# A change to a kernel

A Trainium2 kernel in Tile. Each change is traced through the code before it is run; then its result is given, and at the end why.

## The inputs

From the reference program:

~~~python
D_MODEL = 1024
BATCH = 1
SEQ = 1024
DEPTH = 2
CTX_LEN = 256
GRID_W = 64
BLOCK = 128
WINDOW = 128
ROPE_BASE = 10000.0
NORM_EPS = 1e-6
NEG_INF = -1e30
F32 = jnp.float32
MIX_W = D_MODEL
RW_HEAD = 64
RW_W = MIX_W // 4
RW_HEADS = RW_W // RW_HEAD
RW_DECAY_LORA = 32
RW_ICLR_LORA = 32
RW_GATE_LORA = 64
RW_GN_EPS = 64e-5
DF_W = MIX_W // 4
DF_HEADS = 4
DF_V = DF_W // DF_HEADS
DF_QK = DF_V // 2
GQ_W = MIX_W - RW_W - DF_W
GQ_HEAD = 64
GQ_HEADS = GQ_W // GQ_HEAD
GQ_KV = 2
GQ_GROUP = GQ_HEADS // GQ_KV
D_FF = ((8 * D_MODEL // 3 + 127) // 128) * 128
IN_SIZES = (RW_W, RW_W, RW_W, RW_GATE_LORA, 2 * RW_DECAY_LORA, 2 * RW_ICLR_LORA,
            DF_HEADS * 2 * DF_QK, DF_HEADS * 2 * DF_QK, DF_W,
            GQ_HEADS * GQ_HEAD, GQ_KV * GQ_HEAD, GQ_KV * GQ_HEAD)
IN_W = sum(IN_SIZES)
kernel_name = 'hybrid_rwkv7_diffattn_swa_prefix_dit'
_first_inputs = setup_inputs
_narrow_inputs = setup_inputs
~~~

The reference program's inputs, by name, type and shape:

~~~text
x: float32 [1, 1024, 1024]
c: float32 [1, 1024]
ctx: float32 [1, 256, 1024]
c_ctx: float32 [1024]
ada_w: float32 [2, 1024, 6144]
ada_b: float32 [2, 6144]
norm_g: float32 [2, 4, 1024]
w_in: float32 [2, 1024, 2496]
w_out: float32 [2, 1024, 1024]
rw_conv: float32 [2, 3, 768]
rw_w0: float32 [2, 2, 256]
rw_w_up: float32 [2, 2, 32, 256]
rw_a0: float32 [2, 2, 256]
rw_a_up: float32 [2, 2, 32, 256]
rw_g_up: float32 [2, 64, 256]
rw_k_k: float32 [2, 256]
rw_k_a: float32 [2, 256]
rw_r_k: float32 [2, 4, 64]
rw_ln_g: float32 [2, 256]
rw_ln_b: float32 [2, 256]
df_lambda: float32 [2, 4, 32]
df_norm_g: float32 [2, 64]
gq_sink: float32 [2, 8]
ff_w_gate: float32 [2, 1024, 2816]
ff_w_up: float32 [2, 1024, 2816]
ff_w_down: float32 [2, 2816, 1024]
ff_conv_w: float32 [2, 3, 2816]
ff_conv_b: float32 [2, 2816]
~~~

## The kernel

This version passes the check below. Parts that the changes do not touch are left out, as marked.

~~~python
import math
from contextlib import ExitStack
import numpy as np
import concourse.bass as bass
import concourse.tile as tile
from concourse import mybir
from concourse._compat import with_exitstack
F32 = mybir.dt.float32
F32R = mybir.dt.float32r
BF16 = mybir.dt.bfloat16
I32 = mybir.dt.int32
AF = mybir.ActivationFunctionType
ALU = mybir.AluOpType
AX = mybir.AxisListType
PSUM = bass.MemoryType.PSUM
DRAM = bass.MemoryType.DRAM
D = 1024
T = 1280
NT = 10
NCTX = 2
KD = 8
DFF = 2816
NF = DFF // 128
NEPS = 1e-6
GEPS = 64e-5
CDEC = -0.5 * math.exp(-0.5)
# ... lines 27 to 32 stand in the diff
    out["k_ident"] = np.eye(128, dtype=f)
    s = np.arange(64)
    strict = (s[:, None] < s[None, :]).astype(f)
    incl = (s[:, None] <= s[None, :]).astype(f)
# ... lines 37 to 56 left out
    sg = np.ones((128, 1), f)
# ... lines 58 to 65 left out
    for nm, dim in (("df", 32), ("gq", 64)):
# ... lines 67 to 76 left out
class K:
    def __init__(self, ctx, tc, a, out, stop=None):
# ... lines 79 to 82 left out
        self.dp = ec(tc.tile_pool(name="dram", bufs=1, space=DRAM))
        self.sp = ec(tc.tile_pool(name="small", bufs=1))
        self.uid = 0
        self.banks = {None: ("b", 8)}
    def nm(self, p):
        self.uid += 1
        return f"{p}{self.uid}"
    def al(self, tag, shape, bufs=1, dt=F32, n=None):
        return self.mp.tile(shape, dt, tag=tag, bufs=bufs, name=self.nm(n or tag))
    def sm(self, shape, tag, bufs=2, dt=F32):
        return self.sp.tile(shape, dt, tag=tag, bufs=bufs, name=self.nm(tag))
    def bk(self, n, tag=None):
        tag, bufs = self.banks[tag or n] if (tag or n) in self.banks else self.banks[None]
# ... lines 96 to 103 stand in the diff
        h = self.sm([128, 40], "nh", 4)[:p, :n]
        it = self.sm([128, 40], "ni", 4, I32)[:p, :n]
        t = self.sm([128, 40], "nt", 4)[:p, :n]
        v.tensor_scalar(out=t, in0=ss, scalar1=scale, scalar2=eps, op0=ALU.mult, op1=op1)
        v.tensor_scalar(out=it, in0=t.bitcast(I32), scalar1=1, scalar2=None, op0=ALU.arith_shift_right)
        v.tensor_scalar(out=y.bitcast(I32), in0=it, scalar1=-1.0, scalar2=float(0x5F3759DF), op0=ALU.mult, op1=ALU.add)
        v.tensor_scalar(out=h, in0=t, scalar1=-0.5, scalar2=None, op0=ALU.mult)
        for _ in range(3):
            v.tensor_tensor(out=t, in0=y, in1=y, op=ALU.mult)
            v.tensor_tensor(out=t, in0=t, in1=h, op=ALU.mult)
            v.scalar_tensor_tensor(out=y, in0=t, scalar=1.5, in1=y, op0=ALU.add, op1=ALU.mult)
# ... lines 115 to 124 left out
    def mm3(self, out, lh, ll, rh, rl, first, last):
        mm = self.nc.tensor.matmul
        mm(out, lh, rh, start=first, stop=False)
        mm(out, lh, rl, start=False, stop=False)
        mm(out, ll, rh, start=False, stop=last)
    def consts(self):
# ... lines 131 to 133 left out
        self.scr_mod = [self.dram([2, 6144], f"scr_mod{l}") for l in range(DEPTH)]
        self.scr_raw = self.dram([6, 128, T], "scr_raw")
        self.scr_wa = self.dram([128, T], "scr_wa")
        self.scr_sg = self.dram([64, T], "scr_sg")
# ... lines 138 to 145 stand in the diff
        self.load(r[8:16], a["c_ctx"].rearrange("(k p) -> k p", p=128))
        nc.scalar.activation(t, r, AF.Tanh, scale=0.5)
        nc.vector.tensor_scalar(out=t, in0=t, scalar1=1.0, scalar2=0.5, op0=ALU.add, op1=ALU.mult)
        nc.vector.tensor_tensor(out=t, in0=t, in1=r, op=ALU.mult)
        ps = self.bk("c")
# ... lines 151 to 179 left out
        ps = self.bk("modT")
# ... lines 181 to 199 left out
        ps = self.bk("par")
# ... lines 201 to 211 left out
        self.gmask = c("gmask", [128, 2, 128])
# ... lines 213 to 230 left out
        self.band3 = c("band3", [128, 384], F32R)
# ... lines 232 to 234 left out
        self.identr = c("identr", [128, 128], F32R)
        nc.vector.tensor_copy(self.identr, self.ident)
        self.dng = c("dng", [128, 64])
        self.load(self.dng, a["df_norm_g"][l].partition_broadcast(128))
        self.sink = c("sink", [128, 8])
        self.load(self.sink, a["gq_sink"][l].partition_broadcast(128))
        self.nsink = c("nsink", [128, 8])
# ... lines 242 to 252 left out
        self.nlam = ls[:, 3:4]
# ... lines 254 to 264 left out
        ss = self.sm([128, 4], "nss", 2)
        rs = self.sm([128, 4], "nrs", 2)
# ... lines 267 to 306 left out
    def fm_proj(self, W, o, m, evac, c0=0):
        for t0, n in (((0, 320), (320, 320)) if c0 == 0 else ((c0, 640 - c0),)):
# ... lines 309 to 314 left out
    def rw_proj(self, W, o, j, g, c0=0):
# ... lines 316 to 320 left out
    def rw_lora(self, W, o_gd, o_wd, g, c0=0):
# ... lines 322 to 336 left out
        ps = self.bk("tm")
# ... lines 338 to 345 left out
        pv = ps.rearrange("p (g d) -> p g d", g=g)
        t1 = self.al("ra", [128, 512], 2)
# ... lines 348 to 357 left out
    def attn_proj(self, l, g):
        nc = self.nc
        last = l == DEPTH - 1
        for base, cols in ((0, [(960, 512)]), (512, [(1472, 256), (2240, 256)]), (1024, [(1728, 512)])):
            W = self.wchunk(l, cols)
# ... lines 363 to 378 left out
    def inproj(self, l, src, A, SH):
        last = l == DEPTH - 1
# ... lines 381 to 384 left out
        for g in range(2):
            self.load_hT(src, g, A, SH)
            c0 = 256 if last and g == 0 else 0
            self.attn_proj(l, g)
            W = self.wchunk(l, [(512, 448)])
# ... lines 390 to 392 left out
            W = self.wchunk(l, [(0, 512)])
            for j, cc in ((0, c0), (2, 0), (1, c0), (3, 0)):
                self.rw_proj(W, j * 128, j, g, cc)
    def rw_conv(self, ct, pr, v, last):
# ... lines 397 to 400 left out
        lo, hi = (a if pr < 2 else a - 1), (a + 256 if pr in (0, 4) else a + 257)
        if pr < 2:
            nc.gpsimd.memset(raw[:, :, 0:1], 0.0)
        if pr in (0, 4):
# ... lines 405 to 408 left out
        for i in range(3):
            o = v[:, a:a + 256] if i == 2 else self.al("rk", [128, 256], 4)
            res.append(o)
            if i < j0:
                nc.gpsimd.memset(o, 0.0)
                continue
            w = [self.pt[:, 6 * t + 2 * i + ct:6 * t + 2 * i + ct + 1] for t in range(3)]
            nc.scalar.activation(o, raw[:, i, 1:257], AF.Copy, scale=w[1])
# ... lines 417 to 437 stand in the diff
            wa = self.al("wa", [128, 256], 2)
            self.load(wa, self.scr_wa[:, sl])
            sq = tm1([128, 256], "sq")
            act.activation(sq, k, AF.Square, scale=kkw)
            pk = self.bk("kn")
            for i in range(2):
                mm(pk[:, 2 * i:2 * i + 2], sq[:, i * 128:i * 128 + 128], self.cols[:, 0:2], start=True, stop=True)
            rs = self.sm([128, 4], "kkrs", 2)
# ... lines 446 to 453 left out
            pw = self.bk("wl")
# ... lines 455 to 466 left out
            for d in range(2):
                mm(pa[:, d * 256:d * 256 + 256], self.lora[64:128, d * 256 + ct * 128:d * 256 + ct * 128 + 128], wa[64:128],
                   start=True, stop=True)
                act.activation(ta[:, d], pa[:, d * 256:d * 256 + 256], AF.Tanh, scale=0.5,
                               bias=ph[:, 2 * d + ct:2 * d + ct + 1])
# ... lines 472 to 477 left out
            bs = tm1([128, 256], "bs")
            gp.tensor_tensor(out=bs, in0=kd[:, 0], in1=kd[:, 1], op=ALU.add)
            vv.scalar_tensor_tensor(out=bs, in0=bs, scalar=rkw, in1=r, op0=ALU.mult, op1=ALU.mult)
            bon = self.bk("bon")
            for i in range(2):
                mm(bon[:, 2 * i:2 * i + 2], bs[:, i * 128:i * 128 + 128], self.cols[:, 0:2], start=True, stop=True)
            vv.tensor_copy(st["bon"][:, 4 * pr:4 * pr + 4], bon[:, :4])
            for d in range(2):
                pc = self.bk("cum")
                pcv = pc.rearrange("p (b i t) -> p b i t", b=2, i=2)
                for i in range(2):
                    mm(pcv[:, :, i], thh[:, i, d], self.tri[:, d].rearrange("p (b t) -> p b t", b=2), start=True, stop=False)
                    mm(pcv[:, :, i], thl[:, i, d], self.tri[:, d].rearrange("p (b t) -> p b t", b=2), start=False, stop=True)
                ea = tmp([128, 512], "ea")
# ... lines 492 to 499 stand in the diff
                    gp.tensor_copy(wc[:, 0, 4 * pr:4 * pr + 4], ea[:, 63:256:64])
                else:
                    f = lambda ap: ap[:, ::-1].rearrange("p (c t) -> p c t", c=4)
                    fq = lambda ap: ap.rearrange("p (c t) -> p c t", c=4)[:, ::-1, :]
                    gp.tensor_copy(wc[:, 1, 16 - 4 * pr:20 - 4 * pr], ea[:, 0:256:64][:, ::-1])
                gp.tensor_tensor(out=pq[:, :, 0:64], in0=f(kk), in1=f(ea[:, 256:512]), op=ALU.mult)
                gp.tensor_tensor(out=pq[:, :, 64:128], in0=fq(r), in1=fq(ea[:, 0:256]), op=ALU.mult)
                vv.tensor_tensor(out=kb[:, :, 0:64], in0=f(kd[:, d]), in1=f(eb), op=ALU.mult)
# ... lines 508 to 567 stand in the diff
            for u in range(4):
# ... lines 569 to 585 stand in the diff
            cs = [self.chunk(d, s) for d in range(2)]
            vr = self.al("vr", [128, 64], 2)
            x = 64 * (19 - cs[1])
            nc.gpsimd.tensor_copy(vr, st["v"][:, x:x + 64][:, ::-1])
            for d in range(2):
                nc.tensor.transpose(pb[:, d * 128:d * 128 + 128], st["kb"][d][cs[d] // 4][:, cs[d] % 4], self.ident)
# ... lines 592 to 595 left out
            R = st["R"]
# ... lines 597 to 610 left out
            po = self.bk("ro")
            if s < 19:
# ... lines 613 to 616 left out
                for d in range(2):
                    for h in range(2):
                        hp = slice(64 * h, 64 * h + 64)
# ... lines 620 to 624 left out
                        else:
# ... lines 626 to 628 left out
                            vv.scalar_tensor_tensor(out=o, in0=x, scalar=w, in1=rw, op0=ALU.mult, op1=ALU.add)
                st["R"] = Rn
            if last and s < 4:
                continue
            for d in range(2):
                c = cs[d]
                nat = c if d == 0 else 19 - c
                q = slice(64 * (nat % 2), 64 * (nat % 2) + 64)
# ... lines 637 to 643 stand in the diff
                if nat in st["done"]:
                    vv.tensor_tensor(out=dst, in0=src, in1=dst, op=ALU.add)
                else:
                    act.activation(dst, src, AF.Copy)
                    st["done"].add(nat)
    def rw_readout(self, st, groups):
        nc = self.nc
        vv, gp, act, mm = nc.vector, nc.gpsimd, nc.scalar, nc.tensor.matmul
# ... lines 652 to 665 stand in the diff
            vv.tensor_reduce(out=m, in_=o4, axis=AX.X, op=ALU.add)
            vv.tensor_scalar(out=m, in0=m, scalar1=1.0 / 64, scalar2=None, op0=ALU.mult)
            bc = lambda ap: ap.unsqueeze(2).broadcast_to([128, 2 * n, 64])
            xm = tmp([128, 2 * n, 64], "xm")
            gp.tensor_tensor(out=xm, in0=o4, in1=bc(m), op=ALU.subtract)
            sq = tmp([128, 2 * n, 64], "gsq")
            act.activation(sq, xm, AF.Square)
            vs = self.al("gv", [128, 8], 2)[:, :2 * n]
            vv.tensor_reduce(out=vs, in_=sq, axis=AX.X, op=ALU.add)
            rs = self.al("grs", [128, 8], 2)[:, :2 * n]
# ... lines 676 to 680 left out
            pv = self.bk("vt")
# ... lines 682 to 693 left out
    def raw64(self, c0, t0, n, scale=None):
        r = self.al("q", [128, 4, 64], self.QB)[:, :n]
        self.load(r, self.scr_qkv[t0 * 128:(t0 + n) * 128, c0:c0 + 64].rearrange("(t p) d -> p t d", p=128))
        if scale is not None:
            self.nc.gpsimd.tensor_scalar(out=r, in0=r, scalar1=scale, scalar2=None, op0=ALU.mult)
        return r
    def load_v(self, c0):
        nc = self.nc
        vh = self.al("vh", [128, NT, 2, 64], self.VB, F32R)
        for t0, n in self.tgroups(False):
            v = self.raw64(c0, t0, n)
# ... lines 705 to 712 stand in the diff
        nc = self.nc
        ps = self.bk("stk")
        for t in range(n):
            nc.tensor.transpose(ps[:, t * 128:t * 128 + 128], x[:, t].bitcast(F32), self.ident)
        self.nc.scalar.activation(dst, ps[:, :n * 128], AF.Copy)
    def df_stack(self, dst, raw, n, hi, lo):
        nc = self.nc
        rm = raw.unsqueeze(2).broadcast_to([128, n, 2, 32])
        x = self.al("q4", [128, 4, 4, 32], self.Q4B, F32R)[:, :n]
        nc.scalar.activation(x[:, :, hi], rm, AF.Copy)
        nc.gpsimd.tensor_tensor(out=x[:, :, lo], in0=rm, in1=x[:, :, hi], op=ALU.subtract)
        self.flip(dst, x.rearrange("p t a b -> p t (a b)"), n)
    def pv(self, o, P, kts, vh):
        nc = self.nc
        n = len(kts)
        po = self.bk("pv")[:, 0:256]
        for j0 in range(0, n, 2):
            m = min(2, n - j0)
            hi, lo = self.al("pt", [128, 512], self.PTB, F32R, "pth"), self.al("pt", [128, 512], self.PTB, F32R, "ptl")
            ps = self.bk("pT")
            for j in range(m):
                for u in range(2):
                    c = (2 * j + u) * 128
                    nc.tensor.transpose(ps[:, c:c + 128], P(u, j0 + j), self.ident)
            w = m * 256
            nc.scalar.activation(hi[:, :w], ps[:, :w], AF.Copy)
            nc.vector.tensor_tensor(out=lo[:, :w], in0=ps[:, :w], in1=hi[:, :w], op=ALU.subtract)
            for j in range(m):
                c = slice(j * 256, j * 256 + 256)
                v = vh[:, kts[j0 + j]]
                first, last = j0 + j == 0, j0 + j == n - 1
                if first:
                    nc.tensor.matmul(po, v.rearrange("p a d -> p (a d)"), hi[:, c], start=True, stop=False)
                nc.tensor.matmul(po[0:64], v[:, 0], lo[:, c], start=False, stop=False)
                if not first:
                    nc.tensor.matmul(po, v.rearrange("p a d -> p (a d)"), hi[:, c], start=False, stop=last)
        nc.scalar.activation(o, po, AF.Copy)
    def unflip(self, o, n):
        nc = self.nc
        ps = self.bk("yT")
# ... lines 753 to 890 stand in the diff
            j = self.al("pj", [128, 512], 1, BF16)
            nc.scalar.activation(j, y[h], AF.Square, accum_out=ss[:, h:h + 1])
        nc.vector.tensor_tensor(out=ss[:, 2:3], in0=ss[:, 0:1], in1=ss[:, 1:2], op=ALU.add)
        self.rsqrt(rs, ss[:, 2:3], 1.0 / D, NEPS, 1)
        for h in range(2):
            c = slice(h * 512, h * 512 + 512)
            t = self.al("po", [128, 512], 2)
            nc.vector.scalar_tensor_tensor(out=t, in0=y[h], scalar=rs, in1=gate[:, c], op0=ALU.mult, op1=ALU.mult)
            nc.gpsimd.tensor_tensor(out=x[:, c], in0=x[:, c], in1=t, op=ALU.add)
        self.load(out, x)
    def outproj(self, l, src, dst):
        nc = self.nc
        last = l == DEPTH - 1
        W = [[], []]
        for h in range(2):
            for k in range(KD):
                r = self.al("wr", [128, 512], 3)
                self.load(r, self.a["w_out"][l, k * 128:(k + 1) * 128, h * 512:h * 512 + 512])
                hi = self.al("w", [128, 512], 32, F32R, "oh")
                lo = self.al("w", [128, 512], 32, F32R, "ol")
# ... lines 911 to 949 left out
    def ffn(self, l, src, A, SH, dst):
        nc, a = self.nc, self.a
        vv, act, gp, mm = nc.vector, nc.scalar, nc.gpsimd, nc.tensor.matmul
        last = l == DEPTH - 1
        nm = self.nm
# ... lines 955 to 961 left out
        for W, tiles, halo, zeros in self.ffn_layout(l):
# ... lines 963 to 1036 left out
            for i, (t, c) in enumerate(tiles):
                x = ft([128, D], "x", 3)
                self.load(x, self.xsrc(src, t))
                ss, rs = self.sm([128, 4], "oss", 3), self.sm([128, 1], "ors", 3)
# ... lines 1041 to 1049 left out
    def phase(self, name, banks, psum=True):
        es = ExitStack()
        self.banks = banks
        self.pp = es.enter_context(self.tc.tile_pool(name="ps" + name, bufs=1, space=PSUM, reuse_waits="tile"))
        self.mp = es.enter_context(self.tc.tile_pool(name="sb" + name, bufs=1, reuse_waits="tile"))
        return es
    def run(self):
        for l in range(DEPTH):
            self.l, last = l, l == DEPTH - 1
            src, mid, dst = 2 * l - 1, 2 * l, 2 * l + 1
            with self.phase(f"in{l}", {None: ("b", 8)}):
# ... lines 1061 to 1063 left out
                    self.ada(0, range(4))
                self.params(l)
                A, SH = self.modT(l, 0)
                self.inproj(l, src, A, SH)
# ... lines 1068 to 1094 stand in the diff
            with self.phase(f"ff{l}", {None: ("b", 4)}):
                self.xb = 3
                self.ffn(l, mid, *A2, dst)
ARGS = ["x", "c", "ctx", "c_ctx", "ada_w", "ada_b", "norm_g", "w_in", "w_out", "rw_conv", "rw_w0", "rw_w_up",
        "rw_a0", "rw_a_up", "rw_g_up", "rw_k_k", "rw_k_a", "rw_r_k", "rw_ln_g", "rw_ln_b", "df_lambda",
# ... lines 1100 to 1105 left out
def kernel(**inputs):
# ... lines 1107 to 1113 left out
    for name in ARGS + CONSTS:
        arr = np.ascontiguousarray(np.asarray(inputs[name] if name in ARGS else hc[name]))
        arrays[f"in_{name}_dram"] = arr
        args.append(nc.dram_tensor(f"in_{name}_dram", arr.shape, _mybir.dt.from_np(arr.dtype), kind="ExternalInput").ap())
    args.append(nc.dram_tensor("out_0_dram", (1, 1024, 1024), F32, kind="ExternalOutput").ap())
# ... lines 1119 to 1122 left out
~~~

## The check

Each version is built for the chip and then run in the instruction-level simulator with its race detector on. The run must end, and the outputs must be finite and agree with the reference within bounds. A version can fail by a data race, a semaphore race, a deadlock, NaN or inf, wrong values, a read of memory that it has not written, or a refusal by the build. The simulator fills memory that was never written with NaN and refuses most reads of bytes that still belong to an earlier tile. Tile gives a tile its slot at its first write; tiles of one tag take their slots in the order in which the code first writes them, while other ready work may be reordered; a deadlock over slots is found when the kernel is built.

## Change 1, to the kernel above

~~~diff
--- before.py
+++ after.py
@@ -27,6 +27,7 @@
 NEG = -1e30
 SEGS = ((0, 256), (256, 1024))
 DEPTH = 2
+DF_HEADS = 4
 def host_consts():
     f = np.float32
     out = {}
@@ -96,8 +97,11 @@
         return self.pp.tile([128, 512], F32, tag=tag, bufs=bufs, name=self.nm(n))
     def dram(self, shape, n):
         return self.dp.tile(shape, F32, name=n, tag=n)
-    def load(self, out, in_):
-        self.nc.sync.dma_start(out=out, in_=in_)
+    def load(self, out, in_, after=None):
+        i = self.nc.sync.dma_start(out=out, in_=in_)
+        if after is not None:
+            self.tc.add_manual_dep(i.ins, after.ins.name, mybir.DependencyInfo(
+                mybir.DependencyClass.Sync, mybir.DependencyReason.DATA), reason="late load")
     def rsqrt(self, y, ss, scale, eps, n, op1=ALU.add):
         v = self.nc.vector
         p = ss.shape[0]
@@ -138,8 +142,8 @@
         self.scr_qkv = self.dram([T, 1536], "scr_qkv")
         self.scr_y = self.dram([T, D], "scr_y")
         self.scr_x = [self.dram([T, D], f"scr_x{i}") for i in range(2 * DEPTH - 1)]
-        self.scr_n = self.dram([2, 2, 80 * 1024], "scr_n")
-        self.scr_i = self.dram([2, 2, 2, 80 * 1024], "scr_i")
+        self.scr_n = self.dram([2, 2, 96 * 1024], "scr_n")
+        self.scr_i = self.dram([2, 2, 2, 96 * 1024], "scr_i")
         r = self.cp.tile([16, 128], F32, name="c_rows", tag="c_rows")
         t = self.cp.tile([16, 128], F32, name="c_t", tag="c_t")
         self.load(r[0:8], a["c"].rearrange("o (k p) -> (o k) p", p=128))
@@ -417,21 +421,23 @@
             for t in (0, 2):
                 nc.vector.scalar_tensor_tensor(out=o, in0=raw[:, i, t:t + 256], scalar=w[t], in1=o, op0=ALU.mult, op1=ALU.add)
         return res[0], res[1]
-    def rw_prep(self, ct, last):
-        nc = self.nc
+    def rw_begin(self, ct):
+        st = dict(ct=ct, v=self.al("rv", [128, T], 2), pq=[[None] * 5 for _ in range(2)], kb=[[None] * 5 for _ in range(2)],
+                  R=None, O=None, done=set())
+        st["wc"] = self.sm([128, 2, 20], "wc", 2)
+        st["bon"] = self.sm([128, 20], "bonus", 2)
+        return st
+    def rw_prep(self, st, prs, last):
+        nc = self.nc
+        ct, v, wc = st["ct"], st["v"], st["wc"]
         vv, gp, act, mm = nc.vector, nc.gpsimd, nc.scalar, nc.tensor.matmul
         pt, ph = self.pt, self.ph
         kkw, rkw = pt[:, 22 + ct:23 + ct], pt[:, 26 + ct:27 + ct]
         tmp = lambda sh, n, dt=F32: self.al("rt", sh, 5, dt, n)
         tm1 = lambda sh, n, dt=F32: self.al("r1", sh, 4, dt, n)
-        v = self.al("rv", [128, T], 2)
-        st = dict(ct=ct, v=v, pq=[[None] * 5 for _ in range(2)], kb=[[None] * 5 for _ in range(2)])
-        wc = self.sm([128, 2, 20], "wc", 2)
-        st["wc"] = wc
-        st["bon"] = self.sm([128, 20], "bonus", 2)
         w0c = self.w0b.rearrange("p (d c) -> p d c", d=2)[:, :, ct * 128:ct * 128 + 128]
         w2c = self.lora[0:64].rearrange("p (d c) -> p d c", d=2)[:, :, ct * 128:ct * 128 + 128]
-        for pr in (0, 4, 1, 3, 2):
+        for pr in prs:
             c0 = pr * 256
             sl = slice(c0, c0 + 256)
             r, k = self.rw_conv(ct, pr, v, last)
@@ -492,8 +498,8 @@
                 act.activation(ea, pc, AF.Exp, scale=CDEC)
                 eb = tm1([128, 256], "eb")
                 act.activation(eb, pc[:, 0:256], AF.Exp, scale=-CDEC)
-                pq = self.al("pk", [128, 4, 128], 20, n="pq")
-                kb = self.al("pk", [128, 4, 128], 20, n="kb")
+                pq = self.al("pk", [128, 4, 128], self.PKB, n="pq")
+                kb = self.al("pk", [128, 4, 128], self.PKB, n="kb")
                 if d == 0:
                     f = lambda ap: ap.rearrange("p (c t) -> p c t", c=4)
                     fq = f
@@ -508,60 +514,59 @@
                 vv.tensor_tensor(out=kb[:, :, 64:128], in0=f(ta[:, d]), in1=f(eb), op=ALU.mult)
                 pi = pr if d == 0 else 4 - pr
                 st["pq"][d][pi], st["kb"][d][pi] = pq, kb
-        return st
     @staticmethod
     def chunk(d, s):
         return s if d == 0 else (16 + s if s < 4 else s - 4)
     def rw_gram(self, st, g):
         nc = self.nc
         ct, mm, vv = st["ct"], nc.tensor.matmul, nc.vector
+        s0, ns = self.STEPS[g]
         nv = self.scr_n[ct, g].rearrange("(s u b i j) -> s b i u j", u=4, b=2, i=32, j=32)
-        G = [self.al("G", [128, 4, 128], self.GB) for _ in range(10)]
-        for sp in range(0, 10, 2):
-            pss = [self.bk("gram") for _ in range(2)]
+        G = [self.al("G", [128, 4, 128], self.GB) for _ in range(ns)]
+        for sp in range(0, ns, 2):
+            for h in range(2):
+                ps = self.bk("gram")
+                hp = slice(64 * h, 64 * h + 64)
+                for i in range(2):
+                    for d in range(2):
+                        c = self.chunk(d, s0 + sp + i)
+                        x = (2 * i + d) * 128
+                        mm(ps[:, x:x + 128], st["kb"][d][c // 4][hp, c % 4], st["pq"][d][c // 4][hp, c % 4], start=True, stop=True)
+                for i in range(2):
+                    vv.tensor_tensor(out=G[sp + i][:, h:4:2], in0=ps[:, 256 * i:256 * i + 256].rearrange("p (d c) -> p d c", d=2),
+                                     in1=self.gmask, op=ALU.mult)
             for i in range(2):
-                s = 10 * g + sp + i
-                for d in range(2):
-                    c = self.chunk(d, s)
-                    for h in range(2):
-                        hp = slice(64 * h, 64 * h + 64)
-                        x = (2 * i + d) * 128
-                        mm(pss[h][:, x:x + 128], st["kb"][d][c // 4][hp, c % 4], st["pq"][d][c // 4][hp, c % 4],
-                           start=True, stop=True)
-            for i in range(2):
-                for h in range(2):
-                    vv.tensor_tensor(out=G[sp + i][:, h:4:2], in0=pss[h][:, 256 * i:256 * i + 256].rearrange("p (d c) -> p d c", d=2),
-                                     in1=self.gmask, op=ALU.mult)
                 for b in range(2):
                     self.load(nv[sp + i, b], G[sp + i][64 + 32 * b:96 + 32 * b, :, 32 * b:32 * b + 32])
-        N = self.al("N", [80, 32, 32])
-        self.load(N, self.scr_n[ct, g].rearrange("(p i j) -> p i j", i=32, j=32))
-        Y = self.al("Y", [80, 32, 32])
+        n = ns * 8
+        N = self.al("N", [96, 32, 32])[:n]
+        self.load(N, self.scr_n[ct, g, :n * 1024].rearrange("(p i j) -> p i j", i=32, j=32))
+        Y = self.al("Y", [96, 32, 32])[:n]
         yf = Y.rearrange("p i j -> p (i j)")
         nc.gpsimd.memset(yf, 0.0)
         nc.gpsimd.memset(yf[:, 0:1024:33], 1.0)
-        tmp = self.al("invt", [80, 256])
+        tmp = self.al("invt", [96, 256])[:n]
         for j in range(31, 0, -1):
             w = 32 - j
             o = tmp[:, 0:j * w].rearrange("p (a b) -> p a b", b=w)
-            vv.tensor_tensor(out=o, in0=N[:, 0:j, j].unsqueeze(2).broadcast_to([80, j, w]),
-                             in1=Y[:, j, j:32].unsqueeze(1).broadcast_to([80, j, w]), op=ALU.mult)
+            vv.tensor_tensor(out=o, in0=N[:, 0:j, j].unsqueeze(2).broadcast_to([n, j, w]),
+                             in1=Y[:, j, j:32].unsqueeze(1).broadcast_to([n, j, w]), op=ALU.mult)
             vv.tensor_tensor(out=Y[:, 0:j, j:32], in0=Y[:, 0:j, j:32], in1=o, op=ALU.add)
-        si = self.scr_i[ct, g]
+        si = self.scr_i[ct, g, :, :n * 1024]
         self.load(si[0], yf)
         nc.scalar.activation(N, Y.rearrange("p i j -> p j i"), AF.Copy)
         self.load(si[1], N.rearrange("p i j -> p (i j)"))
         iv = si[0].rearrange("(s u b i j) -> s b i u j", u=4, b=2, i=32, j=32)
-        for sl in range(10):
+        for sl in range(ns):
             gt = G[sl]
-            if sl % 5 == 0:
-                XT = self.al("XT", [128, 20, 32])
+            if sl % 4 == 0:
+                XT = self.al("XT", [128, 16, 32])
                 m1s = XT[96:128].rearrange("p n j -> p (n j)")
-                self.load(XT[64:96], si[1].rearrange("(n b i j) -> b i n j", b=2, i=32, j=32)[0][:, 4 * sl:4 * sl + 20])
+                self.load(XT[64:96], si[1].rearrange("(n b i j) -> b i n j", b=2, i=32, j=32)[0][:, 4 * sl:4 * sl + 16])
             ps = self.bk("off")
-            m1 = m1s[:, sl % 5 * 128:sl % 5 * 128 + 128]
+            m1 = m1s[:, sl % 4 * 128:sl % 4 * 128 + 128]
             for u in range(4):
-                mm(ps[96:128, u * 32:u * 32 + 32], gt[64:96, u, 32:64], XT[64:96, sl % 5 * 4 + u], start=True, stop=True)
+                mm(ps[96:128, u * 32:u * 32 + 32], gt[64:96, u, 32:64], XT[64:96, sl % 4 * 4 + u], start=True, stop=True)
             nc.scalar.activation(m1, ps[96:128, 0:128], AF.Copy)
             for b in range(2):
                 self.load(gt[64 + 32 * b:96 + 32 * b, :, 32 * b:32 * b + 32], iv[sl, b])
@@ -569,17 +574,17 @@
                 mm(ps[64:96, 128 + u * 32:160 + u * 32], m1[:, u * 32:u * 32 + 32], gt[96:128, u, 32:64], start=True, stop=True)
             nc.scalar.activation(gt[64:96, :, 32:64], ps[64:96, 128:256].rearrange("p (u j) -> p u j", u=4), AF.Copy)
         return G
-    GB = 16
+    GB, PKB = 16, 24
+    STEPS = ((0, 8), (8, 12))
     def rw_scan(self, st, g, G, last):
         nc = self.nc
         mm, vv, act = nc.tensor.matmul, nc.vector, nc.scalar
         wc = st["wc"]
         if g == 0:
-            st["R"] = None
             st["O"] = self.al("O", [128, NT, 128])
-            st["done"] = set()
-        for sl in range(10):
-            s = 10 * g + sl
+        s0, ns = self.STEPS[g]
+        for sl in range(ns):
+            s = s0 + sl
             gt = G[sl]
             kv = self.al("kv", [128, 512], 2)
             pb = self.bk("kvt")
@@ -637,7 +642,7 @@
                 if R is not None:
                     mm(po[q, 256 + d * 128:384 + d * 128], st["pq"][d][c // 4][:, c % 4, 64:128], R[:, d], start=True, stop=False)
                 for u in (2 * d, 2 * d + 1):
-                    mm(po[q, 256 + u * 64:320 + u * 64], gt[:, u, 64:128], kv[:, 256 + u * 64:320 + u * 64],
+                    st["end"] = mm(po[q, 256 + u * 64:320 + u * 64], gt[:, u, 64:128], kv[:, 256 + u * 64:320 + u * 64],
                        start=R is None, stop=R is None or u % 2 == 1)
                 dst = st["O"][q, nat // 2]
                 src = po[q, 256 + d * 128:384 + d * 128]
@@ -652,14 +657,14 @@
         ct = st["ct"]
         cc = slice(ct * 128, ct * 128 + 128)
         ln = self.al("r1", [128, 2, 128], 4, n="ln")
-        self.load(ln[:, 0], self.a["rw_ln_g"][self.l, cc].partition_broadcast(128))
-        self.load(ln[:, 1], self.a["rw_ln_b"][self.l, cc].partition_broadcast(128))
+        self.load(ln[:, 0], self.a["rw_ln_g"][self.l, cc].partition_broadcast(128), st["end"])
+        self.load(ln[:, 1], self.a["rw_ln_b"][self.l, cc].partition_broadcast(128), st["end"])
         tmp = lambda sh, n, dt=F32: self.al("rt", sh, 5, dt, n)
         for tiles in groups:
             n = len(tiles)
             t0 = tiles[0]
             sg = tmp([64, n * 128], "sg")
-            self.load(sg, self.scr_sg[:, t0 * 128:(t0 + n) * 128])
+            self.load(sg, self.scr_sg[:, t0 * 128:(t0 + n) * 128], st["end"])
             o = st["O"][:, t0:t0 + n]
             o4 = o.rearrange("p t (h v) -> p (t h) v", h=2)
             m = self.al("gm", [128, 8], 2)[:, :2 * n]
@@ -705,8 +710,8 @@
             nc.scalar.activation(vh[:, t0:t0 + n, 0], v, AF.Copy)
             nc.gpsimd.tensor_tensor(out=vh[:, t0:t0 + n, 1], in0=v, in1=vh[:, t0:t0 + n, 0], op=ALU.subtract)
         return vh
-    VB, KSB, PB, PW, PTB, QSB, QB = 1, 3, 7, 8, 4, 3, 4
-    Q4B = 3
+    VB, KSB, PB, PW, PTB, QSB, QB = 1, 3, 8, (5, 3), 4, 3, 4
+    Q4B, OB = 2, 1
     def tgroups(self, last):
         return [(2, 4), (6, 4)] if last else [(0, 4), (4, 4), (8, 2)]
     def flip(self, dst, x, n):
@@ -753,138 +758,186 @@
         for i in range(n):
             nc.tensor.matmul(ps[:, i * 64:i * 64 + 64], o[:, i * 128:i * 128 + 128], self.fold, start=True, stop=True)
         return ps[:, :n * 64].rearrange("p (t d) -> p t d", t=n)
-    def df_head(self, l, hd):
+    @staticmethod
+    def pipeline(units):
+        units[0][0]()
+        for i, (_, scores, values) in enumerate(units):
+            scores()
+            if i + 1 < len(units):
+                units[i + 1][0]()
+            values()
+    def df_units(self, l):
         nc = self.nc
         vv, act, gp = nc.vector, nc.scalar, nc.gpsimd
         last = l == DEPTH - 1
-        KS = [self.al("ks", [128, T], self.KSB, F32R) for _ in range(2)]
-        for t0, n in self.tgroups(False):
-            kr = self.raw64(256 + hd * 64, t0, n)
-            for m in range(2):
-                self.df_stack(KS[m][:, t0 * 128:(t0 + n) * 128], kr[:, :, 32 * m:32 * m + 32], n, slice(0, 4, 2), slice(1, 4, 2))
-        vh = self.load_v(512 + hd * 64)
-        yb = self.al("yb", [128, NT, 64], 2)
-        for t0, nt in [(2, 4), (6, 4)] if last else [(0, 2), (2, 4), (6, 4)]:
-            QS = []
-            qr = self.raw64(hd * 64, t0, nt, 32 ** -0.5)
-            for m in range(2):
-                S = self.al("qs", [128, 512], self.QSB, F32R)
-                self.df_stack(S[:, :nt * 128], qr[:, :, 32 * m:32 * m + 32], nt, slice(0, 2), slice(2, 4))
-                QS.append(S)
-            po = self.al("osb", [128, 512], 1)
-            rL = self.al("drl", [128, 4], 2)
-            for i0 in range(0, nt, 2):
+        units = []
+        for hd in range(DF_HEADS):
+            hs = {}
+            def head(hd=hd, hs=hs):
+                hs["K"] = [self.al("ks", [128, T], self.KSB, F32R) for _ in range(2)]
+                for t0, n in self.tgroups(False):
+                    kr = self.raw64(256 + hd * 64, t0, n)
+                    for m in range(2):
+                        self.df_stack(hs["K"][m][:, t0 * 128:(t0 + n) * 128], kr[:, :, 32 * m:32 * m + 32], n, slice(0, 4, 2), slice(1, 4, 2))
+                hs["v"] = self.load_v(512 + hd * 64)
+                hs["y"] = self.al("yb", [128, NT, 64], 2)
+            def finish(hd=hd, hs=hs):
+                t0 = 2 if last else 0
+                n = NT - t0
+                y = hs["y"][:, t0:]
+                sq = self.al("ysq", [128, NT, 64], 1, n="dsq")
+                act.activation(sq[:, t0:], y, AF.Square)
+                ss, rs = self.al("dss", [128, NT], 2), self.al("drs", [128, NT], 2)
+                vv.tensor_reduce(out=ss[:, :n], in_=sq[:, t0:], axis=AX.X, op=ALU.add)
+                self.rsqrt(rs[:, :n], ss[:, :n], 1.0 / 64, NEPS, n)
+                gp.tensor_tensor(out=sq[:, t0:], in0=y, in1=rs[:, :n].unsqueeze(2).broadcast_to([128, n, 64]), op=ALU.mult)
+                gp.tensor_tensor(out=sq[:, t0:], in0=sq[:, t0:], in1=self.dng.unsqueeze(1).broadcast_to([128, n, 64]), op=ALU.mult)
+                self.load(self.scr_y[t0 * 128:, 256 + hd * 64:320 + hd * 64].rearrange("(t p) d -> p t d", p=128), sq[:, t0:])
+            groups = [(2, 4), (6, 4)] if last else [(0, 2), (2, 4), (6, 4)]
+            for t0, nt in groups:
+                gs = {}
                 nk = 2 if t0 < NCTX else NT
-                w = nk * 128
-                P2 = []
-                for i in (i0, i0 + 1):
-                    nm, L, cf = self.al("dnm", [128, 2], 4), self.al("dl", [128, 2], 4), self.al("dcf", [128, 4], 4)
-                    P = []
+                def group(t0=t0, nt=nt, hd=hd, gs=gs):
+                    qr = self.raw64(hd * 64, t0, nt, 32 ** -0.5)
+                    gs["Q"] = [self.al("qs", [128, 512], self.QSB, F32R) for _ in range(2)]
                     for m in range(2):
-                        s = self.pp.tile([128, 1536], F32, tag="s", bufs=2, name=self.nm("sc"))
-                        for c0 in range(0, w, 512):
-                            c1 = min(w, c0 + 512)
-                            nc.tensor.matmul(s[:, c0:c1], QS[m][:, i * 128:i * 128 + 128], KS[m][:, c0:c1], start=True, stop=True)
-                        vv.tensor_reduce(out=nm[:, m:m + 1], in_=s[:, :w], axis=AX.X, op=ALU.max, negate=True)
-                        p = self.al("pw", [128, T], self.PW)
-                        act.activation(p[:, :w], s[:, :w], AF.Exp, bias=nm[:, m:m + 1], accum_out=L[:, m:m + 1])
-                        P.append(p)
-                    vv.reciprocal(out=cf[:, 2:4], in_=L)
-                    vv.scalar_tensor_tensor(out=cf[:, 1:2], in0=cf[:, 3:4], scalar=L[:, 0:1], in1=self.nlam,
-                                            op0=ALU.mult, op1=ALU.mult)
-                    gp.tensor_copy(rL[:, i:i + 1], cf[:, 2:3])
-                    p0, p1 = P[0][:, :w], P[1][:, :w]
-                    act.activation(p1, p1, AF.Copy, scale=cf[:, 1:2])
-                    gp.tensor_tensor(out=p0, in0=p0, in1=p1, op=ALU.add)
-                    P2.append(p0)
-                self.pv(po[:, i0 * 128:i0 * 128 + 256], lambda u, j: P2[u][:, j * 128:j * 128 + 128], list(range(nk)), vh)
-            o = self.unflip(po, nt)
-            vv.tensor_tensor(out=yb[:, t0:t0 + nt], in0=o, in1=rL[:, :nt].unsqueeze(2).broadcast_to([128, nt, 64]), op=ALU.mult)
-        t0 = 2 if last else 0
-        n = NT - t0
-        y = yb[:, t0:]
-        sq = self.al("yb", [128, NT, 64], 2, n="dsq")
-        act.activation(sq[:, t0:], y, AF.Square)
-        ss, rs = self.al("dss", [128, NT], 2), self.al("drs", [128, NT], 2)
-        vv.tensor_reduce(out=ss[:, :n], in_=sq[:, t0:], axis=AX.X, op=ALU.add)
-        self.rsqrt(rs[:, :n], ss[:, :n], 1.0 / 64, NEPS, n)
-        gp.tensor_tensor(out=sq[:, t0:], in0=y, in1=rs[:, :n].unsqueeze(2).broadcast_to([128, n, 64]), op=ALU.mult)
-        gp.tensor_tensor(out=sq[:, t0:], in0=sq[:, t0:], in1=self.dng.unsqueeze(1).broadcast_to([128, n, 64]), op=ALU.mult)
-        self.load(self.scr_y[t0 * 128:, 256 + hd * 64:320 + hd * 64].rearrange("(t p) d -> p t d", p=128), sq[:, t0:])
-    def gq_group(self, l, g):
+                        self.df_stack(gs["Q"][m][:, :nt * 128], qr[:, :, 32 * m:32 * m + 32], nt, slice(0, 2), slice(2, 4))
+                    gs["o"] = self.al("osb", [128, 512], self.OB)
+                    gs["r"] = self.al("drl", [128, 4], 3)
+                for i0 in range(0, nt, 2):
+                    us = {}
+                    def prepare(i0=i0, first=t0 == groups[0][0], head=head, group=group):
+                        if i0 == 0:
+                            if first:
+                                head()
+                            group()
+                    def scores(i0=i0, nk=nk, us=us, gs=gs, hs=hs):
+                        us["P"] = [self.df_scores(gs["Q"], hs["K"], gs["r"], i, nk) for i in (i0, i0 + 1)]
+                    def values(i0=i0, t0=t0, nt=nt, nk=nk, us=us, gs=gs, hs=hs, finish=finish, end=t0 == groups[-1][0]):
+                        P = us["P"]
+                        o = gs["o"]
+                        self.pv(o[:, i0 * 128:i0 * 128 + 256], lambda u, j: P[u][:, j * 128:j * 128 + 128], list(range(nk)), hs["v"])
+                        if i0 + 2 == nt:
+                            vv.tensor_tensor(out=hs["y"][:, t0:t0 + nt], in0=self.unflip(o, nt),
+                                             in1=gs["r"][:, :nt].unsqueeze(2).broadcast_to([128, nt, 64]), op=ALU.mult)
+                            if end:
+                                finish()
+                    units.append((prepare, scores, values))
+        return units
+    def df_scores(self, QS, KS, rL, i, nk):
+        nc = self.nc
+        vv, act, gp = nc.vector, nc.scalar, nc.gpsimd
+        w = nk * 128
+        nm, L, cf = self.al("dnm", [128, 2], 4), self.al("dl", [128, 2], 4), self.al("dcf", [128, 4], 4)
+        P = []
+        for m in range(2):
+            s = self.pp.tile([128, 1536], F32, tag="s", bufs=2, name=self.nm("sc"))
+            for c0 in range(0, w, 512):
+                c1 = min(w, c0 + 512)
+                nc.tensor.matmul(s[:, c0:c1], QS[m][:, i * 128:i * 128 + 128], KS[m][:, c0:c1], start=True, stop=True)
+            vv.tensor_reduce(out=nm[:, m:m + 1], in_=s[:, :w], axis=AX.X, op=ALU.max, negate=True)
+            p = self.al("p1w" if m else "p0w", [128, T], self.PW[m])
+            act.activation(p[:, :w], s[:, :w], AF.Exp, bias=nm[:, m:m + 1], accum_out=L[:, m:m + 1])
+            P.append(p)
+        vv.reciprocal(out=cf[:, 2:4], in_=L)
+        vv.scalar_tensor_tensor(out=cf[:, 1:2], in0=cf[:, 3:4], scalar=L[:, 0:1], in1=self.nlam, op0=ALU.mult, op1=ALU.mult)
+        gp.tensor_copy(rL[:, i:i + 1], cf[:, 2:3])
+        p0, p1 = P[0][:, :w], P[1][:, :w]
+        act.activation(p1, p1, AF.Copy, scale=cf[:, 1:2])
+        gp.tensor_tensor(out=p0, in0=p0, in1=p1, op=ALU.add)
+        return p0
+    def gq_units(self, l):
         nc = self.nc
         vv, act, gp, mm = nc.vector, nc.scalar, nc.gpsimd, nc.tensor.matmul
-        last = l == DEPTH - 1
-        KH, KL = self.al("ks", [128, T], self.KSB, F32R), self.al("ks", [128, T], self.KSB, F32R)
-        for t0, n in self.tgroups(False):
-            rm = self.raw64(768 + g * 64, t0, n).unsqueeze(2).broadcast_to([128, n, 2, 64])
-            h = self.al("q4", [128, 4, 2, 64], self.Q4B, F32R)[:, :n]
-            act.activation(h, rm, AF.Copy)
-            self.flip(KH[:, t0 * 128:(t0 + n) * 128], h.rearrange("p t a b -> p t (a b)"), n)
-            x = self.al("q4", [128, 4, 2, 64], self.Q4B, F32R)[:, :n]
-            gp.tensor_tensor(out=x, in0=rm, in1=h, op=ALU.subtract)
-            self.flip(KL[:, t0 * 128:(t0 + n) * 128], x.rearrange("p t a b -> p t (a b)"), n)
-        vh = self.load_v(896 + g * 64)
-        sink, nsink = self.sink[:, 4 * g:4 * g + 4], self.nsink[:, 4 * g:4 * g + 4]
-        for qt in range(2 if last else 0, NT):
-            qr = self.al("q", [128, 4, 64], self.QB)
-            self.load(qr.rearrange("p h d -> p (h d)"), self.scr_qkv[qt * 128:qt * 128 + 128, 1024 + 256 * g:1280 + 256 * g])
-            gp.tensor_scalar(out=qr, in0=qr, scalar1=0.125, scalar2=None, op0=ALU.mult)
-            x = self.al("q4", [128, 4, 2, 64], self.Q4B, F32R)
-            act.activation(x[:, :, 0], qr, AF.Copy)
-            gp.tensor_tensor(out=x[:, :, 1], in0=qr, in1=x[:, :, 0], op=ALU.subtract)
-            QS = self.al("qs", [128, 512], self.QSB, F32R)
-            self.flip(QS, x.rearrange("p t a b -> p t (a b)"), 4)
-            lo, hi = (max(qt - 1, 2), min(qt + 1, NT - 1)) if qt >= NCTX else (0, -1)
-            wl = (hi - lo + 1) * 128
-            bs = self.band3[:, (lo - qt + 1) * 128:(lo - qt + 1) * 128 + wl]
-            M, L = self.al("gm_", [128, 4], 2), self.al("gl_", [128, 4, 4], 2)
-            if not wl:
-                gp.memset(L[:, :, 1], 0.0)
-            po = self.al("osb", [128, 512], 1)
-            for h0 in (0, 2):
-                m2 = self.al("gmx", [128, 2, 2], 4)
-                sx = self.bk("sc")
-                sl = []
-                for u in range(2):
-                    q = QS[:, (h0 + u) * 128:(h0 + u) * 128 + 128]
-                    o = sx[:, u * 256:u * 256 + 256]
-                    mm(o, q, KH[:, 0:256], start=True, stop=False)
-                    mm(o, q, KL[:, 0:256], start=False, stop=True)
-                    if wl:
-                        s = self.bk("sc")
-                        mm(s[:, :wl], self.identr, bs, start=True, stop=False)
-                        mm(s[:, :wl], q, KH[:, lo * 128:lo * 128 + wl], start=False, stop=False)
-                        mm(s[:, :wl], q, KL[:, lo * 128:lo * 128 + wl], start=False, stop=True)
-                        vv.tensor_reduce(out=m2[:, 1, u:u + 1], in_=s[:, :wl], axis=AX.X, op=ALU.max, negate=True)
-                        sl.append(s)
-                vv.tensor_reduce(out=m2[:, 0], in_=sx.rearrange("p (u k) -> p u k", u=2), axis=AX.X, op=ALU.max, negate=True)
-                Mh = M[:, h0:h0 + 2]
-                vv.tensor_tensor(out=Mh, in0=m2[:, 0], in1=nsink[:, h0:h0 + 2], op=ALU.min)
-                if wl:
-                    vv.tensor_tensor(out=Mh, in0=Mh, in1=m2[:, 1], op=ALU.min)
-                px = self.al("p", [128, 512], self.PB)
-                pl = []
-                for u in range(2):
-                    b = M[:, h0 + u:h0 + u + 1]
-                    act.activation(px[:, u * 256:u * 256 + 256], sx[:, u * 256:u * 256 + 256], AF.Exp, bias=b,
-                                   accum_out=L[:, h0 + u, 0:1])
-                    if wl:
-                        p = self.al("p", [128, 512], self.PB)
-                        act.activation(p[:, :wl], sl[u][:, :wl], AF.Exp, bias=b, accum_out=L[:, h0 + u, 1:2])
-                        pl.append(p)
-                def tile_of(u, j):
-                    if j < 2:
-                        return px[:, u * 256 + j * 128:u * 256 + j * 128 + 128]
-                    return pl[u][:, (j - 2) * 128:(j - 1) * 128]
-                self.pv(po[:, h0 * 128:h0 * 128 + 256], tile_of, [0, 1] + list(range(lo, hi + 1)), vh)
-            vv.tensor_tensor(out=M, in0=M, in1=sink, op=ALU.add)
-            act.activation(L[:, :, 2], M, AF.Exp)
-            vv.tensor_reduce(out=L[:, :, 3], in_=L[:, :, 0:3], axis=AX.X, op=ALU.add)
-            vv.reciprocal(out=L[:, :, 3], in_=L[:, :, 3])
-            y = self.al("gy", [128, 4, 64], 1)
-            vv.tensor_tensor(out=y, in0=self.unflip(po, 4), in1=L[:, :, 3:4].broadcast_to([128, 4, 64]), op=ALU.mult)
-            self.load(self.scr_y[qt * 128:qt * 128 + 128, 512 + g * 256:768 + g * 256], y.rearrange("p h d -> p (h d)"))
+        t1 = 2 if l == DEPTH - 1 else 0
+        units = []
+        for g in range(2):
+            hs = {}
+            def head(g=g, hs=hs):
+                hs["K"] = KH, KL = [self.al("ks", [128, T], self.KSB, F32R) for _ in range(2)]
+                for t0, n in self.tgroups(False):
+                    rm = self.raw64(768 + g * 64, t0, n).unsqueeze(2).broadcast_to([128, n, 2, 64])
+                    h = self.al("q4", [128, 4, 2, 64], self.Q4B, F32R)[:, :n]
+                    act.activation(h, rm, AF.Copy)
+                    self.flip(KH[:, t0 * 128:(t0 + n) * 128], h.rearrange("p t a b -> p t (a b)"), n)
+                    x = self.al("q4", [128, 4, 2, 64], self.Q4B, F32R)[:, :n]
+                    gp.tensor_tensor(out=x, in0=rm, in1=h, op=ALU.subtract)
+                    self.flip(KL[:, t0 * 128:(t0 + n) * 128], x.rearrange("p t a b -> p t (a b)"), n)
+                hs["v"] = self.load_v(896 + g * 64)
+            for qt in range(t1, NT):
+                qs = {}
+                lo, hi = (max(qt - 1, 2), min(qt + 1, NT - 1)) if qt >= NCTX else (0, -1)
+                def query(g=g, qt=qt, lo=lo, hi=hi, qs=qs):
+                    qr = self.al("q", [128, 4, 64], self.QB)
+                    self.load(qr.rearrange("p h d -> p (h d)"), self.scr_qkv[qt * 128:qt * 128 + 128, 1024 + 256 * g:1280 + 256 * g])
+                    gp.tensor_scalar(out=qr, in0=qr, scalar1=0.125, scalar2=None, op0=ALU.mult)
+                    x = self.al("q4", [128, 4, 2, 64], self.Q4B, F32R)
+                    act.activation(x[:, :, 0], qr, AF.Copy)
+                    gp.tensor_tensor(out=x[:, :, 1], in0=qr, in1=x[:, :, 0], op=ALU.subtract)
+                    qs["Q"] = self.al("qs", [128, 512], self.QSB, F32R)
+                    self.flip(qs["Q"], x.rearrange("p t a b -> p t (a b)"), 4)
+                    qs["M"], qs["L"] = self.al("gm_", [128, 4], 3), self.al("gl_", [128, 4, 4], 3)
+                    if hi < lo:
+                        gp.memset(qs["L"][:, :, 1], 0.0)
+                    qs["o"] = self.al("osb", [128, 512], self.OB)
+                for h0 in (0, 2):
+                    us = {}
+                    def prepare(qt=qt, h0=h0, head=head, query=query):
+                        if h0 == 0:
+                            if qt == t1:
+                                head()
+                            query()
+                    def scores(g=g, qt=qt, h0=h0, lo=lo, hi=hi, us=us, qs=qs, hs=hs):
+                        us["P"] = [self.gq_scores(g, h, qt, lo, hi, qs, hs) for h in (h0, h0 + 1)]
+                    def values(g=g, qt=qt, h0=h0, lo=lo, hi=hi, us=us, qs=qs, hs=hs):
+                        P = us["P"]
+                        o = qs["o"]
+                        self.pv(o[:, h0 * 128:h0 * 128 + 256], lambda u, j: P[u][j // 3][:, j % 3 * 128:j % 3 * 128 + 128],
+                                [0, 1] + list(range(lo, hi + 1)), hs["v"])
+                        if h0:
+                            M, L = qs["M"], qs["L"]
+                            vv.tensor_tensor(out=M, in0=M, in1=self.sink[:, 4 * g:4 * g + 4], op=ALU.add)
+                            act.activation(L[:, :, 2], M, AF.Exp)
+                            vv.tensor_reduce(out=L[:, :, 3], in_=L[:, :, 0:3], axis=AX.X, op=ALU.add)
+                            vv.reciprocal(out=L[:, :, 3], in_=L[:, :, 3])
+                            y = self.al("gy", [128, 4, 64], 1)
+                            vv.tensor_tensor(out=y, in0=self.unflip(o, 4), in1=L[:, :, 3:4].broadcast_to([128, 4, 64]), op=ALU.mult)
+                            self.load(self.scr_y[qt * 128:qt * 128 + 128, 512 + g * 256:768 + g * 256], y.rearrange("p h d -> p (h d)"))
+                    units.append((prepare, scores, values))
+        return units
+    def gq_scores(self, g, h, qt, lo, hi, qs, hs):
+        nc = self.nc
+        vv, act, mm = nc.vector, nc.scalar, nc.tensor.matmul
+        KH, KL = hs["K"]
+        q = qs["Q"][:, h * 128:h * 128 + 128]
+        M, L = qs["M"], qs["L"]
+        m2 = self.al("gmx", [128, 2], 4)
+        cts = [[0, 1, lo], list(range(lo + 1, hi + 1))] if hi >= lo else [[0, 1]]
+        sc = []
+        for c, kt in enumerate(cts):
+            w = len(kt) * 128
+            s = self.bk("sc")
+            for x, k0, n in ([(0, 0, 256), (256, lo * 128, 128)][:len(kt) - 1] if c == 0 else [(0, kt[0] * 128, w)]):
+                o = s[:, x:x + n]
+                b = (k0 // 128 - qt + 1) * 128
+                mask = k0 >= 256 and k0 // 128 + n // 128 - 1 != qt
+                if mask:
+                    mm(o, self.identr, self.band3[:, b:b + n], start=True, stop=False)
+                mm(o, q, KH[:, k0:k0 + n], start=not mask, stop=False)
+                mm(o, q, KL[:, k0:k0 + n], start=False, stop=True)
+            vv.tensor_reduce(out=m2[:, c:c + 1], in_=s[:, :w], axis=AX.X, op=ALU.max, negate=True)
+            sc.append(s)
+        b = M[:, h:h + 1]
+        vv.tensor_tensor(out=b, in0=m2[:, 0:1], in1=self.nsink[:, 4 * g + h:4 * g + h + 1], op=ALU.min)
+        if len(cts) > 1:
+            vv.tensor_tensor(out=b, in0=b, in1=m2[:, 1:2], op=ALU.min)
+        P = []
+        for c, kt in enumerate(cts):
+            w = len(kt) * 128
+            p = self.al("p", [128, 384], self.PB)
+            act.activation(p[:, :w], sc[c][:, :w], AF.Exp, bias=b, accum_out=L[:, h, c:c + 1])
+            P.append(p)
+        return P
     def post(self, y, ss, rs, gate, x, out):
         nc = self.nc
         for h in range(2):
@@ -1068,27 +1121,32 @@
                 if l == 0:
                     self.ada(0, range(4, 12))
                     self.ada(1, range(12))
-            banks = {None: ("r", 3)}
-            for n in ("sc", "stk", "pT", "yT"):
-                banks[n] = ("a", 4)
-            banks["pv"] = ("o", 1)
+            banks = {None: ("r", 1), "kvt": ("k", 1), "y": ("y", 2), "ro": ("y", 2), "sc": ("s", 2), "pT": ("t", 1)}
+            for n in ("stk", "pv", "yT"):
+                banks[n] = ("o", 1)
+            groups = ([0, 1], [2, 3, 4, 5], [6, 7, 8, 9])[1 if last else 0:]
             with self.phase(f"mx{l}", banks):
                 self.rw_consts(l)
-                self.KSB, self.VB, self.QSB, self.PTB, self.QB = 2, 1, 3, 4, 4
+                self.KSB, self.VB, self.QSB, self.PTB, self.QB, self.OB = 2, 1, 2, 4, 4, 1
                 self.at_consts(l)
+                st = [None, None]
                 for ct in range(2):
-                    st = self.rw_prep(ct, last)
-                    for g in range(2):
-                        G = self.rw_gram(st, g)
-                        self.rw_scan(st, g, G, last)
-                    self.rw_readout(st, ([0, 1], [2, 3, 4, 5], [6, 7, 8, 9])[1 if last else 0:])
-                for g in range(2):
-                    self.gq_group(l, g)
-            with self.phase(f"df{l}", {None: ("a", 2), "sc": ("s", 2), "pv": ("a", 2)}):
-                self.KSB, self.VB, self.QSB, self.PTB, self.QB = 4, 2, 6, 6, 8
+                    st[ct] = self.rw_begin(ct)
+                    self.rw_prep(st[ct], (0, 4, 1), last)
+                    G = self.rw_gram(st[ct], 0)
+                    if ct:
+                        with self.tc.issue_after(st[0]["end"].ins):
+                            self.rw_readout(st[0], groups)
+                    self.rw_scan(st[ct], 0, G, last)
+                    self.rw_prep(st[ct], (3, 2), last)
+                    self.rw_scan(st[ct], 1, self.rw_gram(st[ct], 1), last)
+                with self.tc.issue_after(st[1]["end"].ins):
+                    self.rw_readout(st[1], groups)
+                self.pipeline(self.gq_units(l))
+            with self.phase(f"df{l}", {None: ("o", 1), "pT": ("t", 1)}):
+                self.KSB, self.VB, self.QSB, self.PTB, self.QB, self.OB = 4, 2, 6, 6, 8, 2
                 self.at_consts(l)
-                for h in range(4):
-                    self.df_head(l, h)
+                self.pipeline(self.df_units(l))
             with self.phase(f"op{l}", {None: ("b", 8)}):
                 A2 = self.modT(l, 1)
                 self.outproj(l, src, mid)
~~~

### Trace

1. The hunks, in order.
- `DF_HEADS = 4`: new constant.
- `load`: optional `after`, a manual Sync edge onto the DMA.
- `scr_n`, `scr_i`: 80·1024 to 96·1024 elements.
- `rw_begin` split out; `rw_prep` takes `prs`; tag `pk` 20 to 24 slots.
- `rw_gram`: groups `STEPS = ((0, 8), (8, 12))`, one `gram` tile per head, `N`, `Y`, `invt` on 96 partitions, `XT` of 16 entries.
- `rw_scan`: same steps, records `st["end"]`.
- `rw_readout`: `ln`, `sg` loads wait on `st["end"]`.
- Constants: `PB` 8, `PW` (5, 3), `Q4B` 2, `OB`.
- `pipeline`, `df_units`, `df_scores`, `gq_units`, `gq_scores` replace `df_head`, `gq_group`.
- `run`: new bank maps, interleaved prep, gram, scan, readout; `issue_after`.

2. PSUM banks. Phase mx: r 1, k 1, y 2, s 2, t 1, o 1 = 8. Phase df: `s` tiles are [128, 1536] fp32, 6 KiB = 3 banks, times 2 = 6, plus o 1 and t 1 = 8. Both equal the 8 banks per partition given by the Trainium skill, "PSUM — Partial Sum Buffer".

3. Is data ready for group 0? Steps 0..7. d=0: chunks 0..7, `pi` 0 and 1, from `pr` 0 and 1. d=1: `chunk` gives 16..19 (`pi` 4, `pr` 0), then 0..3 (`pi` 0, `pr` 4). All are in `(0, 4, 1)`. The scan reads `v` at `x = 64 * (19 - cs[1])`: 192..0 for s=0..3, 1216..1024 for s=4..7, written by `pr` 0 and 4. `wc[:, 1, 16 - 4*pr:20 - 4*pr]` covers 16..19 and 0..3; `wc[:, 0]` covers 0..7. Group 1 follows `(3, 2)`, when everything is written.

4. Gram indices. `G[sp+i][:, h:4:2]` gets `u = 2d + h` from `ps[:, 256i:256i+256]`, written at `x = (2i+d)*128`. ns=8: n=64, stores fill s 0..7, 8192 elements each, 65536 = `n * 1024`, exactly what `N` loads. ns=12: n=96, 98304, the whole buffer. `XT` loads `4*sl:4*sl+16`: last 16:32 of 32 for ns=8, 32:48 of 48 for ns=12. `m1s` holds 512 columns; `sl % 4 * 128 + 128` reaches 512.

5. Row tiles in gram. h=0 and h=1 contract on partitions 0:64 and 64:128, and `gram` now falls on tag r with one slot. Can two row tiles write one bank together? Each head allocates its own tile; h=1's first write needs the slot released, after both `vv.tensor_tensor` reads of h=0's tile. That release orders them. All matmuls inside one tile share `hp`.

6. One slot for r. Printed users: `pk` (kn), `pw`, `bon`, `pc`, `gram`, `off`, `pv` (vt). `bon` is copied out before `pc` is written; `pc` is read by `ea` and `eb` before the next; `off` holds both stages in one tile. The readers of `pw`, `pa` and `vt`, and the allocation of `y`, are left out.

7. Slots of `pk`, `G`, `O`. ct 0 writes 12 then 8 tiles. ct 1's prep writes 12 more: 4 in fresh slots, 8 in slots freed by ct 0's scan, which precedes it. ct 0's `pq` and `kb` have no printed reader in the readout. `G`: 8 then 12 tiles on 16 slots; the last 4 need four steps of scan group 0 finished, and they are earlier in the code. `O` has one slot: ct 1's first write, in `rw_scan(st[1], 0)`, comes after `rw_readout(st[0])`, its last reader. `rv`, `wc`, `bonus` have 2 slots for 2 live tiles.

8. Readout tags. `ln` takes an `r1` slot and `sg` an `rt` slot after ct 1's first prep. Those prep tiles are consumed inside prep, and `st[0]["end"]` lies before that prep in the code, so the new edges point backwards and close no cycle. `st["end"]` is set by s=19 in both layers.

9. gq pipeline, `KSB` 2, `VB` 1. Order: scores(i), prepare(i+1), values(i). At the g boundary `head` writes two new `ks` tiles; the old ones are last read in scores(i), earlier. Then `hs["v"] = self.load_v(...)` writes a new `vh` on one slot, while values(i), later in the code, still reads the old `vh` in `pv`. Does that form a cycle? The new write waits for those matmuls. `pv` needs `po` on tag o (one slot), first written after all earlier `stk` tiles, including `query`'s flip. That flip needs `qr` on tag `q`, 4 slots.

10. Count `q`. In `head`: three K tiles, released by `act` and `gp` reads before `load_v`. Then three V tiles, whose readers are the blocked `vh` writes, so they stay held. `qr` is the fourth live tile and takes the slot a K tile freed. `q4` (2 slots) is freed by the K flips; `qs` (2): the old Q is released after scores(i). So the query flip proceeds, `po` gets bank o, values(i) finishes, `vh` is released, and the V copies run. This holds only because Tile may issue `query`'s activation and `gp` work ahead of the blocked `vh` writes, as other ready work. The margin is zero: 3 + 1 = `QB` 4.

11. Other gq tags. `osb` with one slot is allocated in `query` but first written in its own values, after `unflip` read the previous one. `p`: 4 per unit, 8 slots. `sc`: 2 tiles per head on 2 banks, both released by the exps before the next head. `gm_`, `gl_`: 3 slots, 2 live.

12. gq values. qt=2: lo=2, hi=3, `cts` [[0,1,2],[3]]; tile 2 gives `2+1-1 != 2` false, unmasked; tile 3 masked at b=256. qt=5: tile 4 masked at b=0; tiles 5, 6 at b=128, n=256. qt=9: tile 8 masked at b=0, tile 9 unmasked. Skipping the mask on the diagonal is right if the centre of `band3` is zero; with `WINDOW` equal to `BLOCK` every in-block key is inside the window, and the `band3` lines are left out. In bank c=0 the second `start=True` clears bits after the first group finished; data stays, per the same page. `P[u][j // 3]` maps j 0..2 to chunk 0, 3..4 to chunk 1. `L[:,h,0:2]` are written by `accum_out`, or by the memset for context queries.

13. df pipeline. `ks` 4, `vh` 2, `yb` 2 hold two heads; `sq` has its own tag. `p0w`: 2 live of 5; `p1w` dies in scores. `po` and `stk`, `yT` take bank o in code order, each read before the next; `pT` is separate.

14. SBUF. Phase mx gains 8 KiB in `pk`, loses 2 KiB each in `p`, `q4`, `qs` and 0.5 KiB in `XT`; the total cannot be formed.

15. Weighing. No printed line gives a certain fault. The riskiest new access is the `vh` write at the g boundary, closed by `QB` = 4 leaving a slot for `qr`. The remaining risk is a build-time deadlock there or on the single r slot. A pass is forecast.

Verdict before the run: it passes the check (chance of passing: 62 in 100).

### Result

The version passed the check.

## Why change 1 passed

A near version read memory that it had not written, or went out of bounds:

~~~text
RuntimeError: Attempt to read data for sbuf tensor gl_1794_8130 (id: 1393) accessed memory that's potentially conflicting with
  - qkv501_2408 (line 92, id: 426)
~~~

From that version to this one:

~~~diff
--- before.py
+++ after.py
@@ -868,5 +868,5 @@
                 qs = {}
                 lo, hi = (max(qt - 1, 2), min(qt + 1, NT - 1)) if qt >= NCTX else (0, -1)
-                def query(g=g, qt=qt, qs=qs):
+                def query(g=g, qt=qt, lo=lo, hi=hi, qs=qs):
                     qr = self.al("q", [128, 4, 64], self.QB)
                     self.load(qr.rearrange("p h d -> p (h d)"), self.scr_qkv[qt * 128:qt * 128 + 128, 1024 + 256 * g:1280 + 256 * g])
~~~

The most fragile place is `query` in `gq_units`. All units are built before `pipeline` calls any of them, so a closure that does not bind a loop variable sees its last value. This is Python's scoping rule applied to the code.

`def query(g=g, qt=qt, lo=lo, hi=hi, qs=qs)` binds each query tile's own pair. For context tiles 0 and 1 the pair is (0, -1), so `if hi < lo:` holds and `gp.memset(qs["L"][:, :, 1], 0.0)` is issued. That column needs the memset: `gq_scores` takes `cts = [[0, 1]]` there, and `accum_out=L[:, h, c:c + 1]` writes column 0 only.

In the near version `query` saw the pair of qt = 9, (8, 9), and no memset was issued. `scores` still had its own pair and skipped column 1. The message names a `gl_` tile, the tag of `L`. The reader is likely `vv.tensor_reduce(out=L[:, :, 3], in_=L[:, :, 0:3], ...)` in layer 0, since the last layer starts at `t1 = 2`. The bytes still belonged to `qkv501_2408`, a read the simulator refuses. On a chip those stale bytes would likely enter the softmax denominator (not run).

The kernel before the change needed no binding: `if not wl:` ran inside the loop itself.

The trace in hindsight. One clause of step 6 is false: it calls the readers of `pa` left out, but `act.activation(ta[:, d], pa[:, d * 256:d * 256 + 256], AF.Tanh, ...)` is printed; what is left out is the allocation of `pa`. Step 12 came nearest to the real risk with "or by the memset for context queries", but it never tested which `lo`, `hi` the deferred `query` sees. Step 15 ranked the `vh` write highest instead. The result settles the build-time deadlock doubts of steps 6, 9 and 10 and the SBUF total left open in step 14; whether `QB` = 3 deadlocks is not run. Step 6 rested on the left-out readers of `pw` and `vt` and the left-out allocation of `pa`. Step 12 rested on the left-out `band3` lines, and the matching values support its unmasked diagonal tile.

To carry over. When a loop body is turned into closures that run after the loop ends, check each loop variable the closure reads for a default-argument binding, above all one that guards a memset. Then confirm that every column a later reduce reads is written on each branch.
